# A change to a kernel

A Trainium2 kernel in Tile. Each change is traced through the code before it is run; then its result is given, and at the end why.

## The inputs

From the reference program:

~~~python
D_MODEL = 2048
BATCH = 1
SEQ = 256
DEPTH = 1
CHUNK = 64
N_META = 16
D_MIX = D_MODEL
D_POOL = D_MIX // 2
POOL_WINDOWS = (2, 4, 8, 16)
N_POOL_GROUPS = len(POOL_WINDOWS)
POOL_GROUP = D_POOL // N_POOL_GROUPS
D_ATT = D_MIX - D_POOL
HEAD_DIM = 128
N_HEADS = D_ATT // HEAD_DIM
D_IN = D_POOL + 3 * D_ATT + N_HEADS
D_FF = ((8 * D_MODEL // 3 + 255) // 256) * 256
Q_BLOCK = 128
EPS = 1e-6
kernel_name = "hymba_pool_fox_macaron_block"
_drawn_inputs = setup_inputs
def setup_inputs(seed: int = 0) -> dict:
    key = jax.random.key(seed)
    ks = jax.random.split(key, 20)
    f32 = jnp.float32
    def nrm(k, shape, s):
        return jax.random.normal(k, shape, f32) * s
    def gain(k, shape):
        return 1.0 + 0.05 * jax.random.normal(k, shape, f32)
    return {
        "x": jax.random.normal(ks[0], (BATCH, SEQ, D_MODEL), f32),
        "meta_tokens": nrm(ks[1], (N_META, D_MODEL), 1.0),
        "ffn1_norm": gain(ks[2], (DEPTH, D_MODEL)),
        "ffn1_w_gate": nrm(ks[3], (DEPTH, D_MODEL, D_FF), D_MODEL ** -0.5),
        "ffn1_w_up": nrm(ks[4], (DEPTH, D_MODEL, D_FF), D_MODEL ** -0.5),
        "ffn1_w_down": nrm(ks[5], (DEPTH, D_FF, D_MODEL), D_FF ** -0.5),
        "mix_norm": gain(ks[6], (DEPTH, D_MODEL)),
        "w_in": nrm(ks[7], (DEPTH, D_MODEL, D_IN), D_MODEL ** -0.5),
        "b_forget": jax.random.uniform(ks[8], (DEPTH, N_HEADS), f32, minval=1.0, maxval=5.0),
        "q_norm": gain(ks[9], (DEPTH, HEAD_DIM)),
        "k_norm": gain(ks[10], (DEPTH, HEAD_DIM)),
        "pool_w": nrm(ks[11], (DEPTH, N_POOL_GROUPS, POOL_GROUP, POOL_GROUP), POOL_GROUP ** -0.5),
        "pool_scale": 1.0 + 0.1 * jax.random.normal(ks[12], (DEPTH, D_POOL), f32),
        "w_out": nrm(ks[13], (DEPTH, D_MIX, D_MODEL), D_MIX ** -0.5),
        "ffn2_norm": gain(ks[14], (DEPTH, D_MODEL)),
        "ffn2_w_gate": nrm(ks[15], (DEPTH, D_MODEL, D_FF), D_MODEL ** -0.5),
        "ffn2_w_up": nrm(ks[16], (DEPTH, D_MODEL, D_FF), D_MODEL ** -0.5),
        "ffn2_w_down": nrm(ks[17], (DEPTH, D_FF, D_MODEL), D_FF ** -0.5),
    }
def setup_inputs(seed=0):
    import zlib
    import numpy as np
    out = dict(_drawn_inputs(seed))
    spreads = {}
    factors = {'q_norm': 6.121, 'k_norm': 6.045, 'ffn2_norm': 3.357}
    for name, (base, spread) in spreads.items():
        noise = np.random.default_rng([zlib.crc32(name.encode()), seed]).standard_normal(out[name].shape)
        drawn = base * np.exp(spread * noise) if base else spread * noise
        out[name] = __import__('jax').numpy.asarray(drawn.astype(out[name].dtype))
    for name, factor in factors.items():
        out[name] = (out[name] * factor).astype(out[name].dtype)
    return out
~~~

## The kernel

This version passes the check below.

~~~python
from contextlib import ExitStack
import concourse.bass as bass
import concourse.tile as tile
from concourse import mybir
from concourse._compat import with_exitstack
from concourse.masks import make_causal_mask, make_identity
F32 = mybir.dt.float32
F32R = mybir.dt.float32r
BF16 = mybir.dt.bfloat16
AF = mybir.ActivationFunctionType
ALU = mybir.AluOpType
P = 128
D = 2048
ND = D // P
FF = 5632
NF = FF // P
META = 16
SEQ = 256
L = META + SEQ
NH = 8
EPS = 1e-6
HALF = 8
THIRDS = ((0, 16), (16, 32), (32, 44))
WINDOWS = (2, 4, 8, 16)
G1, GM, G2, GQ, GK, PSC, BF = 0, 16, 32, 48, 49, 50, 58
NPAR = 64
@with_exitstack
def hymba_block(ctx: ExitStack, tc: tile.TileContext, t, out: bass.AP):
    nc = tc.nc
    const = ctx.enter_context(tc.tile_pool(name="const", bufs=1))
    rawp = ctx.enter_context(tc.tile_pool(name="rawp", bufs=7))
    hip = ctx.enter_context(tc.tile_pool(name="hip", bufs=4))
    lop = ctx.enter_context(tc.tile_pool(name="lop", bufs=4))
    actp = ctx.enter_context(tc.tile_pool(name="actp", bufs=1))
    tmp = ctx.enter_context(tc.tile_pool(name="tmp", bufs=2))
    tmp1 = ctx.enter_context(tc.tile_pool(name="tmp1", bufs=1))
    psa = ctx.enter_context(tc.tile_pool(name="psa", bufs=4, space=bass.MemoryType.PSUM))
    psb = ctx.enter_context(tc.tile_pool(name="psb", bufs=4, space=bass.MemoryType.PSUM))
    def ps_a(name):
        return psa.tile([P, 512], F32, tag="a", name=name)
    def ps_b(name):
        return psb.tile([P, 512], F32, tag="b", name=name)
    par = const.tile([P, NPAR], F32, tag="par", name="par")
    nc.scalar.dma_start(out=par, in_=t["par"])
    ones = const.tile([P, P], F32, tag="ones", name="ones")
    nc.vector.memset(ones, 1.0)
    ident = const.tile([P, P], F32, tag="ident", name="ident")
    make_identity(nc, ident)
    identb = const.tile([P, P], BF16, tag="identb", name="identb")
    make_identity(nc, identb)
    maskb = const.tile([P, P], BF16, tag="maskb", name="maskb")
    make_causal_mask(nc, maskb, mask_val=-1e30)
    nc.scalar.preload_act_table_set("natural_log_exp_and_others")
    h = []
    for q4 in range(4):
        hq = const.tile([P, 4, L], F32, tag=f"h{q4}", name=f"h{q4}")
        for k0 in (0, 2):
            nc.scalar.dma_start(
                out=hq[:, k0 : k0 + 2, :], in_=t["h0"][:, 4 * q4 + k0 : 4 * q4 + k0 + 2, :]
            )
        h += [hq[:, i, :] for i in range(4)]
    def split(src, n, tag, scale=None, name=""):
        hi = actp.tile([P, L], F32R, tag=f"{tag}h", name=f"{name}h")
        lo = actp.tile([P, L], F32R, tag=f"{tag}l", name=f"{name}l")
        if scale is None:
            nc.scalar.copy(hi[:, :n], src)
            nc.vector.tensor_tensor(
                out=lo[:, :n], in0=src, in1=hi[:, :n].bitcast(F32), op=ALU.subtract
            )
        else:
            nc.scalar.activation(hi[:, :n], src, AF.Copy, scale=scale)
            nc.vector.scalar_tensor_tensor(
                out=lo[:, :n], in0=src, scalar=scale, in1=hi[:, :n].bitcast(F32),
                op0=ALU.mult, op1=ALU.subtract,
            )
        return hi[:, :n], lo[:, :n]
    class Norm:
        def __init__(self, name, off):
            self.name, self.off, self.n, self.acc = name, off, L - off, None
            self.R = tmp1.tile([P, L], F32, tag="R", name=f"R_{name}")[:, : self.n]
        def add(self, i):
            sq = tmp.tile([P, L], F32, tag="sq", name=f"sq_{self.name}{i}")[:, : self.n]
            if self.acc is None:
                self.acc = tmp1.tile([P, L], F32, tag="acc", name=f"acc_{self.name}")[:, : self.n]
                nc.scalar.activation(self.acc, h[i][:, self.off :], AF.Square)
            else:
                nc.scalar.activation(sq, h[i][:, self.off :], AF.Square)
                nc.vector.tensor_add(self.acc, self.acc, sq)
        def finish(self):
            ps = ps_b(f"ps_{self.name}")[:, : self.n]
            nc.tensor.matmul(ps, ones, self.acc, start=True, stop=True)
            v = tmp1.tile([P, L], F32, tag="nv", name=f"v_{self.name}")[:, : self.n]
            nc.vector.tensor_scalar(v, ps, 1.0 / D, EPS, op0=ALU.mult, op1=ALU.add)
            rsqrt(self.R, v, self.n, self.name)
    def rsqrt(out_, v, n, name):
        y = tmp1.tile([P, 2 * L], F32, tag="ry", name=f"ry_{name}")[:, :n]
        s = tmp1.tile([P, 2 * L], F32, tag="rs", name=f"rs_{name}")[:, :n]
        nc.scalar.activation(y, v, AF.Ln)
        nc.scalar.activation(y, y, AF.Exp, scale=-0.5)
        nc.vector.tensor_mul(s, y, y)
        nc.vector.scalar_tensor_tensor(out=s, in0=s, scalar=-0.5, in1=v, op0=ALU.mult, op1=ALU.mult)
        nc.vector.scalar_tensor_tensor(out=out_, in0=s, scalar=1.5, in1=y, op0=ALU.add, op1=ALU.mult)
    items = []
    def W(src, nk, fn):
        items.append(("w", src, nk, fn))
    def C(fn):
        items.append(("c", None, 0, fn))
    def mm3(ps, whl, x, k, first, last):
        wh, wl = whl[0][:, k, :], whl[1][:, k, :]
        nc.tensor.matmul(ps, wh, x[0], start=first, stop=False)
        nc.tensor.matmul(ps, wh, x[1], start=False, stop=False)
        nc.tensor.matmul(ps, wl, x[0], start=False, stop=last)
    def run(items):
        DMA_AHEAD, SPLIT_AHEAD = 6, 2
        ws = [i for i, it in enumerate(items) if it[0] == "w"]
        raws, splits = {}, {}
        st = {"d": 0, "s": 0}
        def do_dma():
            n = st["d"]
            _, src, nk, _ = items[ws[n]]
            raw = rawp.tile([P, HALF, P], F32, tag="raw", name=f"raw{n}")[:, :nk, :]
            nc.sync.dma_start(out=raw, in_=src)
            raws[n] = raw
            st["d"] += 1
        def do_split():
            n = st["s"]
            nk = items[ws[n]][2]
            raw = raws.pop(n)
            hi = hip.tile([P, HALF, P], F32R, tag="hi", name=f"hi{n}")[:, :nk, :]
            lo = lop.tile([P, HALF, P], F32R, tag="lo", name=f"lo{n}")[:, :nk, :]
            nc.scalar.copy(hi, raw)
            nc.vector.tensor_tensor(out=lo, in0=raw, in1=hi.bitcast(F32), op=ALU.subtract)
            splits[n] = (hi, lo)
            st["s"] += 1
        n = 0
        for kind, _, _, fn in items:
            if kind == "c":
                fn()
                continue
            while st["d"] < min(n + 1 + DMA_AHEAD, len(ws)):
                do_dma()
            while st["s"] < min(n + 1 + (SPLIT_AHEAD if n > 8 else 1), len(ws)):
                do_split()
            fn(splits.pop(n))
            n += 1
    def ffn(name, wgu, wd, x, norm, off, after):
        T = L - off
        g = {}
        def gate_up(j):
            first = name == "f1" and j == 0
            units = ((0, 2), (2, 4), (4, 8), (8, 12), (12, 16)) if first else ((0, 8), (8, 16))
            pss = {}
            def start():
                pss[0] = ps_a(f"{name}g{j}")[:, :T]
                pss[1] = ps_b(f"{name}u{j}")[:, :T]
            C(start)
            for lo_, hi_ in units:
                if first:
                    for k in range(lo_, hi_):
                        C(lambda k=k: prep1(k))
                for w in range(2):
                    if name == "f1" and j == 1:
                        for k in range(2 * lo_ // 2 + 4 * w, 2 * lo_ // 2 + 4 * w + 4):
                            C(lambda k=k: norm.add(k))
                    def mul(whl, w=w, lo_=lo_, hi_=hi_):
                        for k in range(lo_, hi_):
                            mm3(pss[w], whl, x[k], k - lo_, k == 0, k == ND - 1)
                    hf = lo_ // HALF
                    W(wgu[j, w, hf, :, lo_ - hf * HALF : hi_ - hf * HALF, :], hi_ - lo_, mul)
            def evac():
                a = tmp.tile([P, L], F32, tag="ea", name=f"{name}a{j}")[:, :T]
                b = tmp.tile([P, L], F32, tag="eb", name=f"{name}b{j}")[:, :T]
                nc.vector.tensor_mul(a, pss[0], norm.R)
                nc.scalar.activation(a, a, AF.Silu)
                nc.vector.tensor_mul(b, pss[1], norm.R)
                nc.vector.tensor_mul(b, b, a)
                g[j] = split(b, T, f"g{j % 16}", name=f"{name}s{j}")
            return evac
        def down(d, third):
            f0, f1 = THIRDS[third]
            pss = {}
            for s in range(f0, f1, HALF):
                nk = min(HALF, f1 - s)
                def mul(whl, s=s, nk=nk):
                    if s == f0:
                        pss[0] = ps_a(f"{name}d{third}_{d}")[:, :T]
                    for k in range(s, s + nk):
                        mm3(pss[0], whl, g[k], k - s, k == f0, k == f1 - 1)
                W(wd[s // HALF, d, :, :nk, :], nk, mul)
            def evac():
                nc.vector.scalar_tensor_tensor(
                    out=h[d][:, off:], in0=pss[0], scalar=0.5, in1=h[d][:, off:],
                    op0=ALU.mult, op1=ALU.add,
                )
                if third == len(THIRDS) - 1:
                    after(d)
            C(evac)
        held = None
        held_j = 1 if name == "f1" else 0
        for third, (f0, f1) in enumerate(THIRDS):
            for j in range(f0, f1):
                evac = gate_up(j)
                if j == 0 and name == "f1":
                    held = evac
                    continue
                if j == held_j:
                    C(norm.finish)
                if held is not None:
                    C(held)
                    held = None
                C(evac)
            for d in range(ND):
                down(d, third)
    x1 = {}
    norm1 = Norm("n1", 0)
    def prep1(k):
        x1[k] = split(h[k], L, f"x{k}", scale=par[:, G1 + k : G1 + k + 1], name=f"x1_{k}")
    x2 = {}
    nm = {}
    def after1(d):
        if d == 0:
            nm["mix"] = Norm("nm", 0)
        nm["mix"].add(d)
        x2[d] = split(h[d], L, f"x{d}", scale=par[:, GM + d : GM + d + 1], name=f"x2_{d}")
    ffn("f1", t["wgu1"], t["wd1"], x1, norm1, 0, after1)
    cu = {}
    heads = [dict() for _ in range(NH)]
    mix = {}
    def in_tile(j, evac):
        pss = {}
        for hf in range(2):
            def mul(whl, hf=hf):
                if hf == 0:
                    pss[0] = ps_a(f"z{j}")[:, :L]
                for k in range(HALF):
                    kk = hf * HALF + k
                    mm3(pss[0], whl, x2[kk], k, kk == 0, kk == ND - 1)
            W(t["win"][j, hf], HALF, mul)
        C(lambda: evac(pss[0]))
    def forget(ps):
        R = nm["mix"].R
        x, e, d, p = (tmp1.tile([NH, L], F32, tag=f"f_{n}", name=f"f_{n}") for n in "xedp")
        nc.vector.tensor_mul(x, ps[:NH, :], R[:NH, :])
        nc.vector.tensor_scalar_add(x, x, par[:NH, BF : BF + 1])
        nc.scalar.activation(e, x, AF.Abs)
        nc.scalar.activation(e, e, AF.Exp, scale=-1.0)
        nc.vector.tensor_scalar_add(d, e, 2.0)
        nc.vector.reciprocal(d, d)
        nc.vector.tensor_mul(e, e, d)
        nc.vector.tensor_mul(d, e, e)
        nc.vector.tensor_scalar_mul(p, d, 1.0 / 17)
        for c in (15, 13, 11, 9, 7, 5, 3):
            nc.vector.scalar_tensor_tensor(
                out=p, in0=p, scalar=1.0 / c, in1=d, op0=ALU.add, op1=ALU.mult
            )
        nc.vector.scalar_tensor_tensor(out=p, in0=p, scalar=1.0, in1=e, op0=ALU.add, op1=ALU.mult)
        nc.vector.tensor_scalar_min(x, x, 0.0)
        nc.vector.scalar_tensor_tensor(out=x, in0=p, scalar=-2.0, in1=x, op0=ALU.mult, op1=ALU.add)
        nc.vector.memset(p, 1.0)
        nc.vector.tensor_tensor_scan(
            out=d, data0=p, data1=x, initial=0.0, op0=ALU.mult, op1=ALU.add
        )
        nc.vector.tensor_scalar_mul(e, d, -1.0)
        cu["q"] = tmp1.tile([P, 2, L], F32, tag="cuq", name="cuq")
        cu["k"] = tmp1.tile([P, 2, L], F32, tag="cuk", name="cuk")
        nc.vector.memset(cu["q"], 1.0)
        nc.vector.memset(cu["k"], 1.0)
        for hd in range(NH):
            r, pl = 32 * (hd % 4), hd // 4
            nc.gpsimd.dma_start(out=cu["q"][r + 1 : r + 2, pl, :], in_=d[hd : hd + 1, :])
            nc.gpsimd.dma_start(out=cu["k"][r : r + 1, pl, :], in_=e[hd : hd + 1, :])
    def evac_kqv(hd, what):
        def f(ps):
            H = heads[hd]
            R = nm["mix"].R
            o = META if what == "q" else 0
            z = tmp.tile([P, L], F32, tag=f"z{what}", name=f"z{what}{hd}")[:, o:]
            nc.vector.tensor_mul(z, ps[:, o:], R[:, o:])
            H[what] = z
            if what != "v":
                if "sq" not in H:
                    H["sq"] = tmp.tile([P, L + SEQ], F32, tag="sqkq", name=f"sqkq{hd}", bufs=1)
                part = slice(0, L) if what == "k" else slice(L, L + SEQ)
                nc.scalar.activation(H["sq"][:, part], z, AF.Square)
        return f
    gqs = const.tile([P, 1], F32, tag="gqs", name="gqs")
    nc.vector.tensor_scalar_mul(gqs, par[:, GQ : GQ + 1], 1.0 / (P ** 0.5))
    def st_norm(hd):
        H = heads[hd]
        n = L + SEQ
        v = tmp1.tile([P, 2 * L], F32, tag="nvkq", name=f"nvkq{hd}")[:, :n]
        for part in (slice(0, L), slice(L, n)):
            m = part.stop - part.start
            ps = ps_b(f"nkq{hd}_{part.start}")[:, :m]
            nc.tensor.matmul(ps, ones, H["sq"][:, part], start=True, stop=True)
            nc.vector.tensor_scalar(v[:, part], ps, 1.0 / P, EPS, op0=ALU.mult, op1=ALU.add)
        r = tmp1.tile([P, 2 * L], F32, tag="rkq", name=f"rkq{hd}")[:, :n]
        rsqrt(r, v, n, f"kq{hd}")
        for what, part, g in (("k", slice(0, L), par[:, GK : GK + 1]), ("q", slice(L, n), gqs)):
            nc.vector.scalar_tensor_tensor(
                out=H[what], in0=H[what], scalar=g, in1=r[:, part], op0=ALU.mult, op1=ALU.mult
            )
    KB = ((0, META), (META, P + META), (P + META, L))
    def st_vt(hd):
        H = heads[hd]
        ps = ps_b(f"vt{hd}")
        vt = tmp.tile([P, 3, P], F32, tag="vt", name=f"vt{hd}")
        for b, (k0, k1) in enumerate(KB):
            if b == 0:
                nc.tensor.matmul(ps[:META, :P], H["v"][:, k0:k1], ident, start=True, stop=True)
            else:
                nc.tensor.transpose(ps[:, b * P : b * P + P], H["v"][:, k0:k1], ident)
        nc.scalar.copy(vt[:META, 0, :], ps[:META, :P])
        nc.scalar.copy(vt[:, 1:3, :], ps[:, P : 3 * P].rearrange("p (b d) -> p b d", d=P))
        H["vt"] = vt
    QB = ((0, P, P + META, 0), (P, 2 * P, L, P + META))
    SW = P + META + L
    def st_qk(hd):
        H = heads[hd]
        ps = ps_b(f"s{hd}")
        for q0, q1, nk, s0 in QB:
            o = ps[:, s0 : s0 + nk]
            nc.tensor.matmul(o, H["q"][:, q0:q1], H["k"][:, :nk], start=True, stop=False)
            r, pl = 32 * (hd % 4), hd // 4
            nc.tensor.matmul(
                o, cu["q"][r : r + 2, pl, META + q0 : META + q1], cu["k"][r : r + 2, pl, :nk],
                start=False, stop=False,
            )
            nc.tensor.matmul(o[:, nk - P :], identb, maskb, start=False, stop=True)
        pr = tmp.tile([P, SW], F32, tag="pr", name=f"pr{hd}")
        st = tmp.tile([P, 8], F32, tag="st", name=f"st{hd}")
        for b, (q0, q1, nk, s0) in enumerate(QB):
            o = ps[:, s0 : s0 + nk]
            mx, sm = st[:, b : b + 1], st[:, 2 + b : 3 + b]
            nc.vector.tensor_reduce(out=mx, in_=o, axis=mybir.AxisListType.X, op=ALU.max, negate=True)
            nc.scalar.activation(pr[:, s0 : s0 + nk], o, AF.Exp, bias=mx, accum_out=sm)
        nc.vector.reciprocal(st[:, 4:6], st[:, 2:4])
        for b, (q0, q1, nk, s0) in enumerate(QB):
            nc.vector.tensor_scalar_mul(
                pr[:, s0 : s0 + nk], pr[:, s0 : s0 + nk], st[:, 4 + b : 5 + b]
            )
        H["pr"] = pr
    def st_pt(hd):
        H = heads[hd]
        pr = H["pr"]
        ps1, ps0 = ps_b(f"pt1_{hd}"), ps_b(f"pt0_{hd}")
        a, b = QB[0][3], QB[1][3]
        nc.tensor.matmul(ps0[:META, 0:P], pr[:, a : a + META], ident, start=True, stop=True)
        nc.tensor.matmul(ps0[:META, P : 2 * P], pr[:, b : b + META], ident, start=True, stop=True)
        nc.tensor.transpose(ps1[:, 0:P], pr[:, a + META : a + META + P], ident)
        nc.tensor.transpose(ps1[:, P : 2 * P], pr[:, b + META : b + META + P], ident)
        nc.tensor.transpose(ps1[:, 2 * P : 3 * P], pr[:, b + META + P : b + L], ident)
        pt0 = tmp.tile([META, 2 * P], F32, tag="pt0", name=f"pt0s_{hd}")
        pt1 = tmp.tile([P, 3 * P], F32, tag="pt1", name=f"pt1s_{hd}")
        nc.scalar.copy(pt0, ps0[:META, : 2 * P])
        nc.vector.tensor_copy(pt1, ps1[:, : 3 * P])
        H["pt"] = (pt0, pt1)
    def st_pv(hd):
        H = heads[hd]
        pt0, pt1 = H["pt"]
        vt = H["vt"]
        ps = ps_b(f"o{hd}")[:, :SEQ]
        nc.tensor.matmul(ps, vt[:META, 0, :], pt0, start=True, stop=False)
        nc.tensor.matmul(ps, vt[:, 1, :], pt1[:, : 2 * P], start=False, stop=False)
        nc.tensor.matmul(ps[:, P:], vt[:, 2, :], pt1[:, 2 * P :], start=False, stop=True)
        mix[NH + hd] = split(ps, SEQ, f"g{NH + hd}", name=f"mix{NH + hd}")
    pooled = {}
    def evac_pool(c):
        def f(ps):
            R = nm["mix"].R
            p0 = tmp.tile([P, L], F32, tag="pz", name=f"pz{c}")
            nc.vector.tensor_mul(p0, ps, R)
            w = WINDOWS[c // 2]
            s, step = p0, 1
            while step < w:
                s2 = tmp.tile([P, L], F32, tag="pw", name=f"pw{c}_{step}")
                a = 2 * step - 1
                nc.vector.tensor_add(s2[:, a:], s[:, a:], s[:, a - step : L - step])
                s, step = s2, 2 * step
            m = tmp.tile([P, SEQ], F32, tag="pm", name=f"pm{c}")
            nc.vector.scalar_tensor_tensor(
                out=m, in0=s[:, META:], scalar=1.0 / w, in1=p0[:, META:], op0=ALU.mult, op1=ALU.subtract
            )
            pooled[c] = split(m, SEQ, f"pl{c % 4}", name=f"pl{c}")
        return f
    def pool_mix(half):
        def mul(whl):
            for gi in range(2):
                gr = 2 * half + gi
                for dt in range(2):
                    ps = ps_b(f"pmx{gr}_{dt}")[:, :SEQ]
                    for ct in range(2):
                        mm3(ps, whl, pooled[2 * gr + ct], gi * 4 + ct * 2 + dt, ct == 0, ct == 1)
                    d = 2 * gr + dt
                    mix[d] = split(ps, SEQ, f"g{d}", scale=par[:, PSC + d : PSC + d + 1], name=f"mix{d}")
        return mul
    at = {}
    def later(slot, fn, *a):
        at.setdefault(slot, []).append(lambda: fn(*a))
    for hd in range(NH):
        b = 3 * hd + 3
        later(b, st_norm, hd)
        later(b + 1, st_vt, hd)
        later(b + 2, st_qk, hd)
        later(b + 4, st_pt, hd)
        later(b + 5, st_pv, hd)
    slot = 0
    order = [(32, forget)]
    for hd in range(NH):
        order += [(16 + hd, evac_kqv(hd, "k")), (8 + hd, evac_kqv(hd, "q")), (24 + hd, evac_kqv(hd, "v"))]
    order += [(c, evac_pool(c)) for c in range(6)]
    tail = [(c, evac_pool(c)) for c in (6, 7)]
    for n, (j, ev) in enumerate(order):
        in_tile(j, (lambda ps, ev=ev, n=n: (nm["mix"].finish() if n == 0 else None, ev(ps))))
        for fn in at.get(n, ()):
            C(fn)
    W(t["pw"][0], HALF, pool_mix(0))
    for j, ev in tail:
        in_tile(j, ev)
    for s in sorted(at):
        if s >= len(order):
            for fn in at[s]:
                C(fn)
    x3 = {}
    wps = {}
    def out_half(d, hf):
        def mul(whl):
            if hf == 0:
                wps[d] = ps_a(f"wo{d}")[:, :SEQ]
            for k in range(HALF):
                src = mix[NH + k] if hf == 0 else mix[k]
                mm3(wps[d], whl, src, k, hf == 0 and k == 0, hf == 1 and k == HALF - 1)
        W(t["wout"][d, hf], HALF, mul)
    def out_evac(d):
        def f():
            nc.vector.tensor_add(h[d][:, META:], wps[d], h[d][:, META:])
            if d == 0:
                nm["f2"] = Norm("n2", META)
            nm["f2"].add(d)
            x3[d] = split(
                h[d][:, META:], SEQ, f"x{d}", scale=par[:, G2 + d : G2 + d + 1], name=f"x3_{d}"
            )
        C(f)
    out_half(0, 0)
    W(t["pw"][1], HALF, pool_mix(1))
    out_half(1, 0)
    out_half(0, 1)
    out_evac(0)
    out_half(1, 1)
    out_evac(1)
    for d in range(2, ND):
        out_half(d, 0)
        out_half(d, 1)
        out_evac(d)
    class Late:
        @property
        def R(self):
            return nm["f2"].R
        def finish(self):
            nm["f2"].finish()
    def after2(d):
        nc.scalar.dma_start(out=out[d], in_=h[d][:, META:])
    ffn("f2", t["wgu2"], t["wd2"], x3, Late(), META, after2)
    run(items)
def _tiles(w):
    k, n = w.shape
    return w.reshape(k // P // HALF, HALF, P, n // P, P).transpose(3, 0, 2, 1, 4)
def kernel(**inputs):
    import numpy as np
    import concourse.bacc as bacc
    from concourse.bass_utils import run_bass_kernel_spmd
    f = {k: np.asarray(v) for k, v in inputs.items()}
    arrays = {}
    h0 = np.concatenate([f["meta_tokens"], f["x"][0]], axis=0)
    arrays["h0"] = h0.T.reshape(ND, P, L).transpose(1, 0, 2)
    for i, n in ((1, "ffn1"), (2, "ffn2")):
        gu = [_tiles(f[f"{n}_w_{w}"][0]) for w in ("gate", "up")]
        arrays[f"wgu{i}"] = np.stack(gu, axis=1)
        wd = f[f"{n}_w_down"][0]
        wd = np.concatenate([wd, np.zeros((4 * P, D), wd.dtype)], axis=0)
        arrays[f"wd{i}"] = wd.reshape(6, HALF, P, ND, P).transpose(0, 3, 2, 1, 4)
    win = f["w_in"][0]
    win = np.concatenate([win, np.zeros((D, P - NH), win.dtype)], axis=1)
    arrays["win"] = _tiles(win)
    arrays["wout"] = _tiles(f["w_out"][0])[:, ::-1]
    pw = f["pool_w"][0].reshape(2, 2, 2, P, 2, P)
    arrays["pw"] = pw.transpose(0, 3, 1, 2, 4, 5).reshape(2, P, HALF, P)
    par = np.zeros((P, NPAR), np.float32)
    for c, n in ((G1, "ffn1_norm"), (GM, "mix_norm"), (G2, "ffn2_norm")):
        par[:, c : c + ND] = f[n][0].reshape(ND, P).T
    par[:, GQ] = f["q_norm"][0]
    par[:, GK] = f["k_norm"][0]
    par[:, PSC : PSC + 8] = f["pool_scale"][0].reshape(8, P).T
    par[:NH, BF] = f["b_forget"][0]
    arrays["par"] = par
    nc = bacc.Bacc("TRN2", target_bir_lowering=False, num_devices=1)
    ins, t = {}, {}
    for n, a in arrays.items():
        a = np.ascontiguousarray(a)
        ins[f"in_{n}"] = a
        t[n] = nc.dram_tensor(f"in_{n}", a.shape, F32, kind="ExternalInput").ap()
    out = nc.dram_tensor("out_0", (ND, P, SEQ), F32, kind="ExternalOutput").ap()
    with tile.TileContext(nc) as tc:
        hymba_block(tc, t, out)
    r = run_bass_kernel_spmd(nc, [ins], core_ids=[0])
    o = r.results[0]["out_0"]
    return np.ascontiguousarray(o.reshape(D, SEQ).T)[None]
~~~

## The check

Each version is built for the chip and then run in the instruction-level simulator with its race detector on. The run must end, and the outputs must be finite and agree with the reference within bounds. A version can fail by a data race, a semaphore race, a deadlock, NaN or inf, wrong values, a read of memory that it has not written, or a refusal by the build. The simulator fills memory that was never written with NaN and refuses most reads of bytes that still belong to an earlier tile. Tile gives a tile its slot at its first write; tiles of one tag take their slots in the order in which the code first writes them, while other ready work may be reordered; a deadlock over slots is found when the kernel is built.

## Change 1, to the kernel above

~~~diff
--- before.py
+++ after.py
@@ -41,7 +41,13 @@
     def ps_b(name):
         return psb.tile([P, 512], F32, tag="b", name=name)
     par = const.tile([P, NPAR], F32, tag="par", name="par")
-    nc.scalar.dma_start(out=par, in_=t["par"])
+    nc.sync.dma_start(out=par, in_=t["par"])
+    zero = tmp.tile([P, L], F32, tag="ea", name="zero")
+    nc.vector.memset(zero, 0.0)
+    zero = zero.bitcast(BF16)
+    warm = ps_a("warm")
+    for _ in range(20):
+        nc.tensor.matmul(warm, zero[:, :P], zero[:, :512], start=True, stop=True)
     ones = const.tile([P, P], F32, tag="ones", name="ones")
     nc.vector.memset(ones, 1.0)
     ident = const.tile([P, P], F32, tag="ident", name="ident")
@@ -51,14 +57,13 @@
     maskb = const.tile([P, P], BF16, tag="maskb", name="maskb")
     make_causal_mask(nc, maskb, mask_val=-1e30)
     nc.scalar.preload_act_table_set("natural_log_exp_and_others")
-    h = []
-    for q4 in range(4):
-        hq = const.tile([P, 4, L], F32, tag=f"h{q4}", name=f"h{q4}")
-        for k0 in (0, 2):
-            nc.scalar.dma_start(
-                out=hq[:, k0 : k0 + 2, :], in_=t["h0"][:, 4 * q4 + k0 : 4 * q4 + k0 + 2, :]
-            )
-        h += [hq[:, i, :] for i in range(4)]
+    hs = [const.tile([P, 4, L], F32, tag=f"h{q}", name=f"h{q}") for q in range(4)]
+    h = [hs[k // 4][:, k % 4, :] for k in range(ND)]
+    FIRST = ((0, 2), (2, 4), (4, 8), (8, 12), (12, 16))
+    def load_h(k0, k1):
+        nc.sync.dma_start(
+            out=hs[k0 // 4][:, k0 % 4 : k0 % 4 + k1 - k0, :], in_=t["h0"][:, k0:k1, :]
+        )
     def split(src, n, tag, scale=None, name=""):
         hi = actp.tile([P, L], F32R, tag=f"{tag}h", name=f"{name}h")
         lo = actp.tile([P, L], F32R, tag=f"{tag}l", name=f"{name}l")
@@ -118,6 +123,8 @@
         def do_dma():
             n = st["d"]
             _, src, nk, _ = items[ws[n]]
+            if n % 2 == 0 and n < 2 * len(FIRST):
+                load_h(*FIRST[n // 2])
             raw = rawp.tile([P, HALF, P], F32, tag="raw", name=f"raw{n}")[:, :nk, :]
             nc.sync.dma_start(out=raw, in_=src)
             raws[n] = raw
@@ -134,11 +141,11 @@
             st["s"] += 1
         n = 0
         for kind, _, _, fn in items:
+            while st["d"] < min(n + 1 + DMA_AHEAD, len(ws)):
+                do_dma()
             if kind == "c":
                 fn()
                 continue
-            while st["d"] < min(n + 1 + DMA_AHEAD, len(ws)):
-                do_dma()
             while st["s"] < min(n + 1 + (SPLIT_AHEAD if n > 8 else 1), len(ws)):
                 do_split()
             fn(splits.pop(n))
@@ -148,7 +155,7 @@
         g = {}
         def gate_up(j):
             first = name == "f1" and j == 0
-            units = ((0, 2), (2, 4), (4, 8), (8, 12), (12, 16)) if first else ((0, 8), (8, 16))
+            units = FIRST if first else ((0, 8), (8, 16))
             pss = {}
             def start():
                 pss[0] = ps_a(f"{name}g{j}")[:, :T]
~~~

### Trace

1. Hunks in order.
   - Setup: `par` moves from the scalar to the sync DMA queue. New tile `zero` (pool `tmp`, tag "ea", [128, 272] F32), a memset, a bitcast to BF16, new PSUM tile `warm` (pool `psa`, tag "a"), 20 matmuls.
   - h load: the eight scalar DMAs become `hs`, `h`, `FIRST` and `load_h` on sync; tags h0 to h3 keep their shapes.
   - `do_dma`: calls `load_h(*FIRST[n // 2])` for even n below 10.
   - `run`: the DMA loop moves above the `kind == "c"` test.
   - `gate_up`: `units` takes `FIRST`, the same five pairs.

2. Warm-up operands. `zero` has 272 × 4 = 1088 bytes per partition, which is 544 BF16 elements. The memset covers the whole tile. The matmuls read `zero[:, :P]` (256 bytes) and `zero[:, :512]` (1024 bytes), both inside the written 1088. Is the read under the BF16 view ordered after the memset? The view is of the same tile, and Tile tracks accesses by tile, so the vector write orders the first matmul. Zero bits are 0.0 in BF16, so every product is finite.

3. Legality of the matmul. Stationary is 128 × 128, moving is 128 × 512, both BF16 in SBUF. The output is [128, 512] F32, 2048 bytes, exactly one bank, the limit that the Trainium skill's PSUM page gives for one matmul. `start=True` on each of the 20 overwrites. All 20 come from TensorE into one bank as a full array tile; the TensorE page says matmuls start and complete in program order, so the repeated writes cannot collide. Nobody reads `warm`, so no stale read arises.
   The bitcast changes the element size. The passing lines bitcast only F32R to F32. The byte arithmetic is whole (one F32 to two BF16 in a contiguous last dimension), and start alignment is met. Whether the method widens the last dimension is builder behaviour not printed; it remains a small residual.

4. Slots of tag "a". First writes in code order: `warm`, then `f1g0`, `f1g1`, `f1g2`, `f1g3`. With four buffers, `f1g3` is the first that needs the slot of `warm`. Could that slot stay held? Its release depends on its accessors, the 20 matmuls, which depend only on the memset. It is free long before. During the held period `f1g0` stays live until after `norm.finish` at j = 1, so `f1g0` and `f1g1` coexist: two slots. That closes without a cycle.

5. Slots of tag "ea". Two buffers: `zero`, then the `a` tile of j = 0, then that of j = 1. The second reuses the slot of `zero` after the warm matmuls have read it. The shape is identical, so no pool grows. Tag "eb" is untouched.

6. Who writes `h` before the first read? Simulate `run`. The first item is `C(start)` with n = 0. The moved loop runs while d < min(0 + 7, len(ws)), so `do_dma` runs for 0 through 6. Loads emitted at 0, 2, 4, 6 are (0,2), (2,4), (4,8), (8,12). Only then do `start`, `prep1(0)` and `prep1(1)` run. They read h[0], h[1], written by the first load. Without the moved loop these reads would have preceded the load in the code; the moved loop closes this.

7. Middle and last loads. `prep1(2)` and `prep1(3)` come after weights 0 and 1: loaded. `prep1(4..7)` come before weight 4, and `prep1(8..11)` before weight 6: both loaded at n = 0. When n = 1 DMA 7 is made; when n = 2 DMA 8 is made, preceded by (12,16). `prep1(12)` comes before weight 8, when n = 8. Its load is six weights earlier in the code. The first `norm.add` of j = 1 runs when n = 10, with all 16 slices written. `par` is written by a setup line, before any `prep1`, and `gqs` also follows it.

8. Indices of `load_h`. (0,2) gives `hs[0][:, 0:2]`; (2,4) gives `hs[0][:, 2:4]`; (4,8) gives `hs[1][:, 0:4]`; (8,12) gives `hs[2][:, 0:4]`; (12,16) gives `hs[3][:, 0:4]`. Each DRAM slice has the same [128, k1-k0, 272] shape. No pair crosses a tile of four. `h[k]` is `hs[k // 4][:, k % 4, :]`, the former mapping. No guard allows a second load: n is below 10 once only, so later residual updates of h are not overwritten.

9. Raw slots after the moved loop. At count n the loop makes DMA n + 6 at the latest. With seven buffers it reuses raw n - 1. Has that split been written in the code already? The count becomes n only after `fn(splits.pop(n - 1))`, so the split of n - 1 is before it. At n = 0 it makes exactly seven, raw0 to raw6. At the end, min with len(ws) stops the loop, and `ws[n]` stays in range for trailing C items.

10. Can the shared sync queue close a cycle? Order there in the code: par, h(0,2), raw0, raw1, h(2,4), raw2, raw3, h(4,8), raw4, raw5, h(8,12), raw6, raw7, h(12,16), raw8. raw7 waits for the readers of raw0, that is, its scalar copy and vector subtract. Those follow `prep1(0)` and `prep1(1)`, which need par and h(0,2), both ahead in code order. Even if h(12,16) sat behind raw7, and so behind split 0, split 0 never needs h[12]. raw8 waits for split 1. The splits take hi/lo slots: four buffers, and split 4 needs the matmuls of weight 0, which need x1[0], x1[1] only. At weight 8, x1[12..15] need h(12,16), which needs no slot that a split must free. No loop back.

11. Ordering of DMAs. The DMA page says two DMAs on one queue are not ordered in completion. Here par, the h pieces and the raw tiles write disjoint bytes, and each reader waits through Tile for its own transfer. For the reused raw slot, the reader of the old tile finished after the old DMA had completed, so the new write is ordered.

12. Weighing. The removed scalar DMAs took no explicit waits with them. The table preload and mask builders are unchanged. The riskiest new access is the read of h[0] in `prep1(0)`, closed by the DMA loop now above the `kind == "c"` branch; for h[12], it is closed by DMA 8 at n = 2. The remaining doubt is the size-changing bitcast. No fault was found, so the forecast is a pass.

Verdict before the run: it passes the check (chance of passing: 90 in 100).

### Result

The version passed the check.

## Why change 1 passed

A near version read memory that it had not written, or went out of bounds:

~~~text
RuntimeError: Attempt to read data for sbuf tensor h0_102 (id: 11) accessed memory that's uninitialized
~~~

From that version to this one:

~~~diff
--- before.py
+++ after.py
@@ -43,4 +43,10 @@
     par = const.tile([P, NPAR], F32, tag="par", name="par")
     nc.sync.dma_start(out=par, in_=t["par"])
+    zero = tmp.tile([P, L], F32, tag="ea", name="zero")
+    nc.vector.memset(zero, 0.0)
+    zero = zero.bitcast(BF16)
+    warm = ps_a("warm")
+    for _ in range(20):
+        nc.tensor.matmul(warm, zero[:, :P], zero[:, :512], start=True, stop=True)
     ones = const.tile([P, P], F32, tag="ones", name="ones")
     nc.vector.memset(ones, 1.0)
@@ -136,9 +142,9 @@
         n = 0
         for kind, _, _, fn in items:
+            while st["d"] < min(n + 1 + DMA_AHEAD, len(ws)):
+                do_dma()
             if kind == "c":
                 fn()
                 continue
-            while st["d"] < min(n + 1 + DMA_AHEAD, len(ws)):
-                do_dma()
             while st["s"] < min(n + 1 + (SPLIT_AHEAD if n > 8 else 1), len(ws)):
                 do_split()
~~~

The change drops the setup transfers of `h0` and fills h from inside `do_dma`, through `load_h(*FIRST[n // 2])`. The items before the first weight are kind "c": `start`, `prep1(0)` and `prep1(1)`, and the last two read h[0] and h[1]. The place most easily broken is therefore the point in `run` where the first `do_dma` is called.

Here the loop `while st["d"] < min(n + 1 + DMA_AHEAD, len(ws))` stands above `if kind == "c"`. At n = 0 it makes DMAs 0 to 6, which emit the h pieces (0,2), (2,4), (4,8) and (8,12) before any `prep1`. The last piece, (12,16), comes with DMA 8 at n = 2, and `prep1(12)` comes at n = 8.

The near version kept the loop below the `continue`, so `prep1(0)` was traced before any load, and its read had no earlier write to depend on. Its message names `h0_102` as uninitialized, which fits the tile tagged h0 that `prep1(0)` reads; that reader is likely, since the message names only the tensor. The near version also lacked the warm-up matmuls, but they touch no h tile.

The rule comes from the message together with the stated check: for reads such as those of `prep1`, bytes must be written, in code order, before they are read.

The trace in hindsight. Step 6 decided it: it ran `run` at n = 0, counted seven DMAs and four h pieces, and said that without the moved loop the reads of h[0] and h[1] would precede the load, which is what the near version's message shows. Step 7 carried the same check to (12,16), with six weights between n = 2 and n = 8. Steps 9 and 10 closed the ring of seven raw slots and the shared sync queue; the pass agrees with them in the build and the simulator. The doubt left in step 3, whether `zero.bitcast(BF16)` widens the last dimension, rested on builder behaviour that is not printed; the pass settles that the build accepts it and the slices read written bytes. A chip run is not run.

To carry over. When a load moves from setup into a lazily called prefetch routine, run the item loop from its first item and check that the prefetch is called before the first compute item that reads the loaded tile, then check the last piece in the same way.
